# A change to a kernel

A Trainium2 kernel in raw Bass. Each change is traced through the code before it is run; then its result is given, and at the end why.

## The inputs

From the reference program:

~~~python
D_MODEL = 1024
BATCH = 1
SEQ = 512
DEPTH = 2
N_EVEN = (DEPTH + 1) // 2
N_ODD = DEPTH // 2
D_FF = 2816
MIX_WIDTH = D_MODEL
HALF = MIX_WIDTH // 2
CONV_WIDTH = 4
RG_WIDTH = HALF
RG_BLOCKS = 8
RG_BLK = RG_WIDTH // RG_BLOCKS
RG_C = 8.0
ML_HEADS = 4
ML_DH = HALF // ML_HEADS
ML_CHUNK = 64
ML_NORM_EPS = 1e-6
RK_WIDTH = HALF
RK_HEADS = 8
RK_DH = RK_WIDTH // RK_HEADS
RK_DECAY_LORA = 32
RK_A_LORA = 32
RK_G_LORA = 64
RK_NORM_EPS = 64e-5
GLA_HEADS = 4
GLA_DK = 64
GLA_DV = HALF // GLA_HEADS
GLA_GATE_LORA = 16
GLA_TAU = 16.0
GLA_CHUNK = 64
GLA_NORM_EPS = 1e-5
DEEPNORM_ALPHA = (2.0 * DEPTH) ** 0.25
DEEPNORM_BETA = (8.0 * DEPTH) ** -0.25
LN_EPS = 1e-5
EVEN_SIZES = (RG_WIDTH, RG_WIDTH, 2 * HALF, HALF, HALF, 2 * ML_HEADS)
EVEN_IN = sum(EVEN_SIZES)
RK_SIZES = (RK_WIDTH, RK_WIDTH, RK_WIDTH, RK_DECAY_LORA, RK_A_LORA, RK_G_LORA)
RK_IN = sum(RK_SIZES)
GLA_SIZES = (GLA_HEADS * GLA_DK, GLA_HEADS * GLA_DK, HALF, GLA_GATE_LORA, HALF)
GRID_W = 64
NA_KH = 8
def setup_inputs(seed=0):
    out = dict(first_inputs(seed))
    for name, value in second_inputs(seed + 1).items():
        if name != "x":
            out[name + "_2"] = value
    return out
def setup_inputs(seed=0):
    import zlib
    import numpy as np
    out = dict(_drawn_inputs(seed))
    spreads = {}
    factors = {'mem_norm_g_2': 2.716}
    for name, (base, spread) in spreads.items():
        noise = np.random.default_rng([zlib.crc32(name.encode()), seed]).standard_normal(out[name].shape)
        drawn = base * np.exp(spread * noise) if base else spread * noise
        out[name] = __import__('jax').numpy.asarray(drawn.astype(out[name].dtype))
    for name, factor in factors.items():
        out[name] = (out[name] * factor).astype(out[name].dtype)
    return out
~~~

## The kernel

This version passes the check below. Parts that the changes do not touch are left out, as marked.

~~~python
from contextlib import ExitStack, nullcontext
import numpy as np
import concourse.bass as bass
from concourse import mybir
from dataclasses import dataclass
F32 = mybir.dt.float32
F32R = mybir.dt.float32r
ALU = mybir.AluOpType
ACT = mybir.ActivationFunctionType
AX_X = mybir.AxisListType.X
P = 128
S = 512
D = 1024
KT = D // P
DEPTH = 2
DFF = 2816
FT = DFF // P
FH = FT // 2
# ... lines 19 to 22 left out
PRIME = 4
# ... lines 24 to 34 left out
class Signal:
    def __init__(self, sem, base=PRIME):
        self.sem, self.base = sem, base
    def at(self, n):
        return self.base + n
    def advance(self, n):
        self.base += n
# ... lines 42 to 62 left out
    at = 0
# ... lines 64 to 119 left out
    at, out = 0, {}
# ... lines 121 to 129 left out
        at = start[name]
# ... lines 131 to 163 left out
class Chain:
# ... lines 165 to 170 left out
    def wait(self, n=None):
        self.eng.wait_ge(self.sig.sem, self.sig.at(self.n if n is None else n))
# ... lines 173 to 192 left out
def program(nc, t):
# ... lines 194 to 196 left out
    ctx = ExitStack()
    with ctx:
        def sb(name, shape, dt=F32, scope=ctx):
            return scope.enter_context(nc.sbuf_tensor(name, shape, dt))
        signals = {}
        def signal(name):
            if name not in signals:
                signals[name] = Signal(ctx.enter_context(nc.semaphore(name)))
            return signals[name]
# ... lines 206 to 211 stand in the diff
        cols = sb("cols", [P, n_cols])
        stats = sb("stats", [P, 2, S])
        const_names = list(constants())
        consts = sb("consts", [P, 2, P])
        first_block = ExitStack()
        mixer_consts = sb("mixer_consts", [P, len(const_names) - 2, P], F32, first_block)
        two_banks = ctx.enter_context(nc.psum_tensor("banks01", [P, 2 * S], F32))
        bank = [two_banks[:, 0:S], two_banks[:, S:]]
# ... lines 220 to 223 left out
        raw_loaded = [ctx.enter_context(nc.semaphore(f"raw_loaded{s}")) for s in range(2)]
# ... lines 225 to 229 left out
        hi_ready, lo_ready, chunk_used = signal("hi_ready"), signal("lo_ready"), signal("chunk_used")
# ... lines 231 to 239 left out
        scaled, x_ready, split_ready = signal("scaled"), signal("x_ready"), signal("split_ready")
        act_ready, product_ready, rounded = signal("act_ready"), signal("product_ready"), signal("rounded")
        rest_ready, z_ready = signal("rest_ready"), signal("z_ready")
# ... lines 243 to 253 left out
        kv_values, kv_keys = signal("kv_values"), signal("kv_keys")
# ... lines 255 to 258 left out
        inverse_ready, upper_ready = signal("inverse_ready"), signal("upper_ready")
        columns_zero = signal("columns_zero")
        pool_zero, r_scaled = signal("pool_zero"), signal("r_scaled")
        conv_a, conv_b = signal("conv_a"), signal("conv_b")
        x_kept = nc.dram_tensor("x_kept", (P, KT, S), F32, kind="Internal").ap()
        x_stored = Signal(ctx.enter_context(nc.semaphore("x_stored")), 0)
# ... lines 265 to 270 stand in the diff
        def end_stage(**counts):
            for name, n in counts.items():
                signals[name].advance(n)
            stage_no[0] += 1
        def half(n0, i, u):
            return i + (n0 + u) // 2
        def fetch(sp, n0, i, u, size):
            c, s = i * 2 + (n0 + u), (n0 + u) % 2
            sp.wait_ge(lo_ready.sem, c + (PRIME - 1))
            sp.dma_start(raw[:, s, 0:size], t["weights"][c, :, 0:size]).then_inc(raw_loaded[s], 16)
        def split_hi(act, n0, i, u, size):
            c, s = i * 2 + (n0 + u), (n0 + u) % 2
            act.wait_ge(raw_loaded[s], (half(n0, i, u) + 1) * 16)
            act.wait_ge(chunk_used.sem, c + (PRIME - 1))
            act.activation(w_hi[:, s, 0:size], raw[:, s, 0:size], ACT.Copy).then_inc(hi_ready.sem, 1)
        def split_lo(dve, n0, i, u, size):
            c, s = i * 2 + (n0 + u), (n0 + u) % 2
            dve.wait_ge(hi_ready.sem, c + (PRIME + 1))
            dve.tensor_tensor(w_lo[:, s, 0:size], raw[:, s, 0:size], w_hi[:, s, 0:size].bitcast(F32),
                              ALU.subtract).then_inc(lo_ready.sem, 1)
        def for_chunks(eng, n, body, unroll=2, peel=2):
            turns = max(0, (n - peel) // unroll)
            if turns > 1:
                with eng.Fori(0, turns) as i:
                    for u in range(unroll):
                        body(i * (unroll // 2) + u // 2, u % 2)
            else:
                turns = 0
            for j in range(turns * unroll, n):
                body(j // 2, j % 2)
        def ahead(step, eng, n0, n, k):
            def body(i, u):
                if isinstance(i, int):
                    c = n0 + 2 * i + u + k
                    if c < n_chunks:
                        step(eng, c - c % 2, 0, c % 2, plan[c][1])
                else:
                    step(eng, n0 + k, i, u, plan[n0][1])
            return body
        def wide(g, k):
            return g[:, k:k + 4, :].rearrange("p a b -> p (a b)")
        def linear(pe, out, s, at, kts, hi, lo, first=True, last=True, group=True):
            wh, wl = (w_hi[:, s, :], w_lo[:, s, :]) if isinstance(s, int) else s
            for n, k in enumerate(kts):
                w = slice(at + n * P, at + n * P + P)
                pe.matmul(out, wh[:, w], hi(k), start=first and n == 0, stop=False, skip_group_check=not group)
                pe.matmul(out, wh[:, w], lo(k), start=False, stop=False, skip_group_check=not group)
                mm = pe.matmul(out, wl[:, w], hi(k), start=False, stop=last and n == len(kts) - 1,
                               skip_group_check=not group)
            return mm
# ... lines 321 to 329 left out
        def stage_block(joined=False):
# ... lines 331 to 336 left out
        with stage_block() as block:
            @block.sync
            def _(sp):
                for sig in (hi_ready, lo_ready, chunk_used):
                    sp.sem_inc(sig.sem, PRIME)
                sp.sem_inc(raw_loaded[0], 16)
# ... lines 343 to 367 left out
        HS = S // 2
        halves = (slice(0, HS), slice(HS, S))
# ... lines 370 to 496 left out
        def lead_counts():
# ... lines 498 to 500 left out
            counts = dict(lead_scaled=n, lead_shifted=n, x_ready=n, rounded=n, split_ready=n)
# ... lines 502 to 504 left out
        SHIFT = 4
        BEFORE = 6
# ... lines 507 to 511 left out
        def centre_vector(dve, n, scale, b, before=BEFORE, shift=SHIFT):
# ... lines 513 to 537 left out
        def half_stats(pe, nb, t):
# ... lines 539 to 542 left out
            pe.matmul(b[:, HS:S], const["mean_d"], nb.sq[:, 1, halves[t]], start=False, stop=True,
                      skip_group_check=True).then_inc(half_means[nb.p].sem, 1)
        def half_tiles(pe, nb, tiles, hi, lo, first, c=None):
# ... lines 546 to 578 left out
        def half_variance(dve, nb, t):
            var = half_var[nb.p]
            dve.wait_ge(var.sem, var.at(2 * t + 1))
            dve.tensor_tensor(stats[:, 0, halves[t]], bank[7 - t][:, HS:S], stats[:, 1, halves[t]],
                              ALU.subtract).then_inc(var.sem, 1)
# ... lines 584 to 589 left out
        def half_part_sum(pool, nb, t):
# ... lines 591 to 595 left out
            pool.tensor_tensor(acc, acc, X[:, KT - 2, halves[t]], ALU.add).then_inc(half_part[nb.p].sem, 1)
            pool.wait_ge(half_squared[nb.p].sem, half_squared[nb.p].at(2 * t + 1))
            pool.tensor_tensor(accq, accq, nb.sq[:, 0, halves[t]], ALU.add).then_inc(half_part[nb.p].sem, 1)
        def half_square(act, nb, t):
            act.wait_ge(half_means[nb.p].sem, half_means[nb.p].at(t + 1))
            act.activation(stats[:, 1, halves[t]], bank[7 - t][:, 0:HS], ACT.Square).then_inc(half_var[nb.p].sem, 1)
# ... lines 602 to 607 left out
        def sums_pool(pool, acc, accq, sq, n=KT - 1, shift=SHIFT):
            for k in range(1, shift):
                pool.wait_ge(z_ready.sem, z_ready.at(k + 1))
                pool.wait_ge(zsum_ready.sem, zsum_ready.at(k - 1))
                pool.tensor_tensor(acc, acc if k > 1 else X[:, 0, :], X[:, k, :], ALU.add).then_inc(zsum_ready.sem, 1)
            for k in range(1, n):
                pool.wait_ge(centred.sem, centred.at(k + 1))
                pool.wait_ge(part_ready.sem, part_ready.at(k - 1))
                pool.tensor_tensor(acc, acc if k > 1 else X[:, 0, :], X[:, k, :], ALU.add).then_inc(part_ready.sem, 1)
# ... lines 617 to 619 left out
        EARLY = dict(zsum_ready=SHIFT - 1, mean_ready=1, centred=KT - 2, square_ready=KT - 2, square_used=KT - 3,
                     part_ready=KT - 3, z_ready=KT - 2)
        LATE = dict(half_psum=2, half_shifted=2, half_centred=4, half_squared=4, half_part=4, half_means=2, half_var=4,
                    half_rstd=4)
        def swiglu(l, which):
            n0 = c_next[0]
            n1 = n0 + FT
            c_next[0] = n1 + 2 * KT
# ... lines 628 to 633 stand in the diff
                prod = sb(nm + "prod", [P, 2, S], F32, scope)
                acc, accq, sq = prod[:, 0, :], prod[:, 1, :], silu
                hi, lo = x_parts()
                joined = norm[0] is not None
                lead_tiles = 2 * KT if joined else KT
# ... lines 639 to 649 stand in the diff
                            s, j = (n0 + u) % 2, i * 2 + u
                            pe.wait_ge(lo_ready.sem, j + (PRIME + n0 + 1))
                            pe.wait_ge(product_ready.sem, product_ready.at(-1) + j)
# ... lines 653 to 661 stand in the diff
                        def down(i, v, first=False):
                            for u in range(2):
                                s = (n1 + u) % 2
                                pe.wait_ge(lo_ready.sem, i * 4 + (PRIME + n1 + 2 * v + u + 1))
# ... lines 666 to 680 stand in the diff
                            for v in range(2):
                                down(i, v)
                        shift_tensor(pe, acc)
                        g, h = (lambda k: g_hi[:, k, :]), (lambda k: g_lo[:, k, :])
                        for v in range(2):
                            pe.wait_ge(lo_ready.sem, PRIME + c6 + v + 1)
                            pe.wait_ge(z_ready.sem, z_ready.at(BEFORE - 1 + v))
                            linear(pe, bank[4 + v][:, :], (c6 + v) % 2, 0, range(FH, FT), g, h, last=False, group=False)\
                                .then_inc(chunk_used.sem, 1)
                        half_tiles(pe, nb, [((c6 + v) % 2, 0, range(0, FH)) for v in range(2)], g, h, False, c6 + 2)
# ... lines 691 to 722 stand in the diff
                                for k in range(BEFORE):
                                    square_scalar(act, k, accq, sq)
                        act.preload_act_table_set(LOG_EXP)
                        square_half(act, nb, 0, 0)
                        early_hi(act, nb, n1 + 2 * KT, 0)
                        square_half(act, nb, 0, 1)
                    @block.vector
                    def _(dve):
                        split = ahead(split_lo, dve, n0, FT, 1)
                        def rest(i, u):
                            j = i * 2 + u
                            dve.wait_ge(act_ready.sem, act_ready.at(1) + j)
# ... lines 735 to 760 stand in the diff
                        half_shift(dve, nb)
                        split2(BEFORE, 1)
                        split2(BEFORE + 1, 0)
                        half_residual(dve, nb, 0, 0)
                        half_residual(dve, nb, 0, 1)
# ... lines 766 to 786 stand in the diff
            c = c0 + j
            return linear(pe, bank[i][:, :], c % 2, (v * KT + kts[0]) * P, kts, *x_parts(), first=first, last=not first,
                          group=False)
        def mixer_out(l, begun, rest, ready):
            n0 = c_next[0]
            n = KT // 2
            c_next[0] = n0 + n
            scope = ExitStack()
            with scope:
                nm = f"o{stage_no[0]}_"
                sq = sb(nm + "sq", [P, 2, S], F32, scope)
                sums = sb(nm + "sums", [P, 2, S], F32, scope)
# ... lines 799 to 802 left out
                early = tuple((early_his[:, v, :], early_los[:, v, :]) for v in range(2))
                acc, accq = sums[:, 0, :], sums[:, 1, :]
                hi, lo = x_parts()
                nb = Boundary(l, 1, 1.0 / ALPHA, (4, 5), (None, n0 + n - 1), acc, accq, sq, 1 - norm[0].p, early, n0, False)
                with stage_block(True) as block:
# ... lines 808 to 811 left out
                    def _(pe):
                        for j in range(n):
                            u = j % 2
                            s = (n0 + u) % 2
                            pe.wait_ge(lo_ready.sem, PRIME + n0 + j + 1)
# ... lines 817 to 822 left out
                            if j < begun:
                                part_of_output(pe, n0, 2 * j, rest, False).then_inc(psum_ready.sem, 1)
                                part_of_output(pe, n0, 2 * j + 1, rest, False).then_inc(chunk_used.sem, 1)
                            else:
                                linear(pe, bank[2 * u][:, :], s, 0, range(KT), hi, lo).then_inc(psum_ready.sem, 1)
# ... lines 828 to 832 left out
                    def _(act):
                        split = ahead(split_hi, act, n0, n, 1)
# ... lines 835 to 844 left out
                    def _(dve):
                        split = ahead(split_lo, dve, n0, n, 1)
# ... lines 847 to 893 left out
                def at(kb, *shape, rows=P):
                    n = int(np.prod(shape))
                    ap = arena[0:rows, kb * 256:kb * 256 + n]
                    return ap.rearrange("p (a b) -> p a b", b=shape[-1])
# ... lines 898 to 905 left out
        def even_project(n0, at, U, QK, O, VT, fr, rate, ucol):
# ... lines 907 to 913 left out
            hi, lo = x_parts()
# ... lines 915 to 917 left out
            with stage_block(True) as block:
# ... lines 919 to 965 left out
                def _(act):
                    ch = Chain(act, act_chain)
                    split = ahead(split_hi, act, n0, n, 1)
# ... lines 969 to 1160 left out
                    def sums(h):
                        pe.wait_ge(h_ready.sem, h_ready.at(h))
                        for st in range(ST):
                            pe.wait_ge(masked.sem, masked.at(ST * h + st + 1))
                            pe.matmul(bank[4][:, span(st)], VT[:, st, h * P:(h + 1) * P], W[h % 2][:, st, span(st)],
                                      start=st == 0, stop=st == ST - 1)
                            mm = pe.matmul(bank[5][:, span(st)], const["ones"], W[h % 2][:, st, span(st)],
                                           start=st == 0, stop=st == ST - 1)
                        mm.then_inc(attended.sem, 1)
# ... lines 1170 to 1339 left out
                def at(kb, *shape, rows=P):
                    n = int(np.prod(shape))
                    ap = arena[0:rows, int(kb * 256):int(kb * 256) + n]
                    return ap if len(shape) == 1 else ap.rearrange("p (a b) -> p a b", b=shape[1])
# ... lines 1344 to 1351 left out
        def gla(n0, at, RK, one_less, OG, lora, scan_reset):
            n = ODD_TILES // 2 - 2
            C, NB, H4 = 64, S // P, 4
            NC = S // C
# ... lines 1356 to 1625 left out
        def rwkv(n0, at, RK, one_less, OG, GO, lora, reset):
            C, NB = 64, S // P
            NC = S // C
# ... lines 1629 to 1665 left out
        def rwkv_features(n0, at, RK, one_less, KD, BI, BV, GO, last, masks, kappa, lora, reset):
            C = 64
# ... lines 1668 to 2565 left out
        def post_tiles(pe, nb, tiles, hi, lo, first, c=None, used=0):
# ... lines 2567 to 2618 left out
        FINISH = dict(square_ready=SPLIT, square_used=SPLIT - 1, z_ready=SPLIT)
# ... lines 2620 to 2703 left out
        def attend(l, Q, KM, VM, o_hi, o_lo, work, factor):
            NP, NG = KT // 2, 12
# ... lines 2706 to 3193 left out
                        def g_tile(g, n):
                            def tile(k):
                                if n == 0 and k == FT - 1:
                                    pe.wait_ge(rest_ready.sem, rest_ready.at(FT))
                                return g[:, k, :]
                            return tile
# ... lines 3200 to 3251 left out
                        def body(i, u, b):
                            split(i, u)
                            taps(i, u, b)
                            round_(i + u - 1, 1 - u)
# ... lines 3256 to 3319 left out
                        def body(i, u, at):
                            split(i, u)
                            factors(i, u, at)
                            product(i + u - 1, 1 - u)
                            outer(i, u, at)
# ... lines 3325 to 3346 left out
                        def body(i, u):
                            j = i * 2 + u
                            pool.wait_ge(rounded.sem, rounded.at(2 * KT + 1) + j)
                            pool.tensor_tensor(g_lo[:, j, :], prod[:, u, :], g_hi[:, j, :].bitcast(F32),
                                               ALU.subtract).then_inc(rest_ready.sem, 1)
# ... lines 3352 to 3396 left out
        at = 64 * (b % 2)
# ... lines 3398 to 3401 left out
    tile, first = np.arange(4), np.array([0, 8, 24, 32])
# ... lines 3403 to 3408 left out
        at = np.broadcast_to(kr - r + 7, seen.shape), np.where(seen, key - col + 15, 0)
# ... lines 3410 to 3448 left out
~~~

## The check

Each version is built for the chip and then run in the instruction-level simulator with its race detector on. The run must end, and the outputs must be finite and agree with the reference within bounds. A version can fail by a data race, a semaphore race, a deadlock, NaN or inf, wrong values, a read of memory that it has not written, or a refusal by the build. The simulator fills memory that was never written with NaN and refuses most reads of bytes that still belong to an earlier tile.

## Change 1, to the kernel above

~~~diff
--- before.py
+++ after.py
@@ -206,6 +206,8 @@
         raw = sb("raw", [P, 2, CHUNK])
         w_hi = sb("w_hi", [P, 2, CHUNK], F32R)
         w_lo = sb("w_lo", [P, 2, CHUNK], F32R)
+        with ExitStack() as same_place:
+            x_turned = sb("x_turned", [P, KT, S], F32R, same_place)
         X = sb("X", [P, KT, S])
         x_hi = sb("x_hi", [P, KT, S], F32R)
         x_lo = sb("x_lo", [P, KT, S], F32R)
@@ -265,6 +267,9 @@
         x_back = Signal(ctx.enter_context(nc.semaphore("x_back")), 0)
         gate_psum, branch_ready, o_rounded, o_ready = (signal(n) for n in ("gate_psum", "branch_ready", "o_rounded", "o_ready"))
         top_ready = signal("top_ready")
+        block_hi, block_lo, block_used, block_sums = (signal(n) for n in ("block_hi", "block_lo", "block_used", "block_sums"))
+        combined, first_copied = signal("combined"), signal("first_copied")
+        t_raw, t_rounded, t_low, t_rest = (signal(n) for n in ("t_raw", "t_rounded", "t_low", "t_rest"))
         bias_loaded = [Signal(ctx.enter_context(nc.semaphore(f"bias_loaded{n}")), 0) for n in range(2)]
         groups_loaded = [Signal(ctx.enter_context(nc.semaphore(f"groups_loaded{n}")), 0) for n in range(2)]
         stage_no = [0]
@@ -628,6 +633,8 @@
             scope = ExitStack()
             with scope:
                 nm = f"f{stage_no[0]}_"
+                with ExitStack() as same_place:
+                    g_plain = sb(nm + "g_plain", [P, 2 * FT, S], F32, same_place)
                 g_hi = sb(nm + "g_hi", [P, FT, S], F32R, scope)
                 g_lo = sb(nm + "g_lo", [P, FT, S], F32R, scope)
                 silu = sb(nm + "silu", [P, 2, S], F32, scope)
@@ -639,11 +646,58 @@
                 c6 = n1 + 2 * KT - 4
                 nb = Boundary(l, which, 0.5 / ALPHA, (4, 5), (c6 + 2, c6 + 3), acc, accq, sq, 1 - norm[0].p if joined else 0,
                               tuple((wide(g_hi, k), wide(g_lo, k)) for k in (FH, FH + 4)), c6 + 2, True)
+                h0, h1 = halves
+                S0, LATE = 3, 10
+                own, other = n0 % 2, 1 - n0 % 2
+                def block4(g, k):
+                    return g[:, k:k + 2, :].rearrange("p a b -> p (a b)").rearrange("p (k t) -> p k t", t=HS)
+                def weight_block(w, j, q):
+                    at = q % 4 * 512
+                    return w[:, other if q < 4 or isinstance(j, int) and j == FT - 1 else own, at:at + 512]
+                def raw_block(u, b):
+                    return raw[:, (n0 + u) % 2, 512 * b:512 * b + 512]
+                def sum_block(m):
+                    return g_plain[:, 18 + m, :]
+                def block_source(u, q):
+                    return (raw_block(u, 2), sum_block(1), sum_block(2), sum_block(0), raw_block(u, 3), raw_block(u, 1),
+                            sum_block(3))[q]
+                T1R, T2R, T3R, T4R = X[:, 0:4, h1], X[:, 4:8, h1], block4(g_plain, 14), X[:, 4:8, h0]
+                T_RAW = {1: T2R, 2: T3R, 3: T1R, 5: T4R}
+                T_HIGH = {1: block4(g_hi, 10), 2: block4(g_hi, 12), 3: x_turned[:, 0:4, h0], 5: block4(g_hi, 16)}
+                T_LOW = {1: x_turned[:, 4:8, h1], 2: block4(g_hi, 14), 3: x_turned[:, 0:4, h1], 5: x_turned[:, 4:8, h0]}
+                U1, U2, U3 = stats[:, 1, h0], stats[:, 0, h0], stats[:, 0, h1]
+                REGIONS = (0, 1, 2, 3, 0, 2, 3)
+                def region(u, r):
+                    return bank[2 * u + r // 2][:, halves[r % 2]]
+                def used_of(j, q):
+                    return block_used.at(-6 * S0 + q + 1) + j * 6
+                def combined_of(j, n):
+                    return combined.at(-5 * S0 + n) + j * 5
                 with stage_block(True) as block:
                     @block.sync
                     def _(sp):
-                        for_chunks(sp, FT, ahead(fetch, sp, n0, FT, 2))
-                        for_chunks(sp, 2 * KT, ahead(fetch, sp, n1, 2 * KT, 2))
+                        first = ahead(fetch, sp, n0, FT, 2)
+                        second = ahead(fetch, sp, n1, 2 * KT, 2)
+                        first(0, 0)
+                        first(0, 1)
+                        if joined:
+                            for t_ in range(2):
+                                sp.wait_ge(rounded.sem, rounded.at((t_ + 1) * KT))
+                                sp.dma_start(x_kept[:, :, halves[t_]], X[:, :, halves[t_]]).then_inc(x_stored.sem, 16)
+                        with sp.Fori(1, FT // 2 - 1) as i:
+                            for u in range(2):
+                                first(i, u)
+                        for u in range(2):
+                            first(FT // 2 - 1, u)
+                        second(0, 0)
+                        sp.wait_ge(block_used.sem, used_of(FT - 1, 5))
+                        sp.dma_start(X[:, :, :], x_kept if joined else t["x"]).then_inc(x_back.sem, 16)
+                        second(0, 1)
+                        with sp.Fori(1, KT - 1) as i:
+                            for u in range(2):
+                                second(i, u)
+                        for u in range(2):
+                            second(KT - 1, u)
                     @block.tensor
                     def _(pe):
                         def gate_up(i, u):
@@ -653,9 +707,39 @@
                             linear(pe, bank[2 * u][:, :], s, 0, range(KT), hi, lo)
                             linear(pe, bank[2 * u + 1][:, :], s, KT * P, range(KT), hi, lo)\
                                 .then_inc(chunk_used.sem, 1)
+                        def block_product(j, u, q):
+                            if q == 6:
+                                pe.wait_ge(lo_ready.sem, j + (PRIME + n0 + 1))
+                            else:
+                                pe.wait_ge(block_lo.sem, block_lo.at(-6 * S0 + q + 1) + j * 6)
+                            if q == 0:
+                                pe.wait_ge(product_ready.sem, product_ready.at(-1) + j)
+                            elif q >= 4:
+                                pe.wait_ge(combined.sem, combined_of(j, q - 3))
+                            wh, wl = weight_block(w_hi, j, q), weight_block(w_lo, j, q)
+                            out = region(u, REGIONS[q])
+                            for k in range(4):
+                                if q in T_RAW:
+                                    xh, xl = T_HIGH[q][:, k, :], T_LOW[q][:, k, :]
+                                else:
+                                    kt, h = {0: (k, h0), 4: (4 + k, h0), 6: (4 + k, h1)}[q]
+                                    xh, xl = x_hi[:, kt, h], x_lo[:, kt, h]
+                                w = slice(k * P, k * P + P)
+                                pe.matmul(out, wh[:, w], xh, start=k == 0 and q < 4, stop=False, skip_group_check=True)
+                                pe.matmul(out, wh[:, w], xl, start=False, stop=False, skip_group_check=True)
+                                mm = pe.matmul(out, wl[:, w], xh, start=False, stop=k == 3, skip_group_check=True)
+                            mm.then_inc((chunk_used if q == 6 else block_used).sem, 1)
+                        def blocks_of(j, u):
+                            for q in range(7):
+                                if j is S0:
+                                    if q in (1, 2):
+                                        pe.wait_ge(t_low.sem, t_low.at(q))
+                                    elif q in (3, 5):
+                                        pe.wait_ge(t_rest.sem, t_rest.at(q // 2))
+                                block_product(j, u, q)
                         def g_tile(g, first):
                             def tile(k):
-                                if first and k in (FH - 1, FT - 2, FT - 1):
+                                if first and k >= FH - 1:
                                     pe.wait_ge(rest_ready.sem, rest_ready.at(k + 1))
                                 return g[:, k, :]
                             return tile
@@ -666,15 +750,19 @@
                                 if u == 0:
                                     pe.wait_ge(z_ready.sem, z_ready.at(-1 + v) + i * 2)
                                 linear(pe, bank[4 + v][:, :], s, 0, range(FH * u, FH * u + FH), g_tile(g_hi, first),
-                                       g_tile(g_lo, first), first=u == 0, last=u == 1).then_inc(chunk_used.sem, 1)
+                                       g_tile(g_lo, False), first=u == 0, last=u == 1).then_inc(chunk_used.sem, 1)
                         if joined:
                             lead_tensor(pe, n0)
                         else:
                             whole_lead_tensor(pe, n0)
                             gate_up(0, 1)
-                        with pe.Fori(1, FT // 2) as i:
+                        gate_up(1, 0)
+                        blocks_of(S0, 1)
+                        with pe.Fori(2, FT // 2 - 1) as i:
                             for u in range(2):
-                                gate_up(i, u)
+                                blocks_of(i * 2 + u, u)
+                        for j in (FT - 2, FT - 1):
+                            blocks_of(j, j % 2)
                         down(0, 0, first=True)
                         down(0, 1)
                         with pe.Fori(1, BEFORE // 2) as i:
@@ -691,32 +779,125 @@
                     @block.scalar
                     def _(act):
                         split = ahead(split_hi, act, n0, FT, 1)
-                        def rest(i, u):
-                            j = i * 2 + u
+                        split2 = ahead(split_hi, act, n1, 2 * KT, 1)
+                        def silu_of(j, u):
                             act.wait_ge(chunk_used.sem, j + (PRIME + n0 + 1))
                             act.wait_ge(product_ready.sem, product_ready.at(-1) + j)
                             act.activation(silu[:, u, :], bank[2 * u][:, :], ACT.Silu).then_inc(act_ready.sem, 1)
+                        def half_silu(j, u, t_):
+                            act.wait_ge(combined.sem, combined_of(j, 4 - t_))
+                            z = silu[:, u, halves[t_]]
+                            ins = act.activation(z, z, ACT.Silu)
+                            if t_ == 0:
+                                ins.then_inc(act_ready.sem, 1)
+                        def round_g(j, u):
                             act.wait_ge(product_ready.sem, product_ready.at(1) + j)
                             act.activation(g_hi[:, j, :], prod[:, u, :], ACT.Copy).then_inc(rounded.sem, 1)
-                        def body(i, u):
-                            split(i, u)
-                            rest(i, u)
+                        def late_round(j):
+                            act.wait_ge(product_ready.sem, product_ready.at(1) + j)
+                            if j < 18:
+                                act.wait_ge(block_used.sem, used_of(FT - 1, 1 if j < 12 else 2 if j < 16 else 5))
+                            else:
+                                act.wait_ge(lo_ready.sem, PRIME + n1)
+                            act.activation(g_hi[:, j, :], g_plain[:, FT + j, :], ACT.Copy).then_inc(rounded.sem, 1)
+                        def rest(i, u):
+                            silu_of(i * 2 + u, u)
+                            round_g(i * 2 + u, u)
+                        def block_high(j, u, q):
+                            if q in (0, 4, 5):
+                                act.wait_ge(raw_loaded[(n0 + u) % 2], half_loads(j, u))
+                            else:
+                                act.wait_ge(block_sums.sem, block_sums.at(-4 * S0 + (0, 2, 3, 1, 0, 0, 4)[q]) + j * 4)
+                            if j is S0:
+                                act.wait_ge(chunk_used.sem, PRIME + n0 + (2 if q < 4 else 3))
+                            elif isinstance(j, int) and j == FT - 1 and q >= 4:
+                                act.wait_ge(block_used.sem, used_of(j, q - 4))
+                            elif q == 6:
+                                act.wait_ge(chunk_used.sem, j + (PRIME + n0))
+                            else:
+                                act.wait_ge(block_used.sem, used_of(j - 1, q))
+                            act.activation(weight_block(w_hi, j, q), block_source(u, q), ACT.Copy)\
+                                .then_inc((hi_ready if q == 6 else block_hi).sem, 1)
+                        def half_loads(j, u):
+                            if isinstance(j, int):
+                                return ((n0 + j) // 2 + 1) * 16
+                            return (j - u) * 8 + ((n0 + u) // 2 + 1) * 16
+                        def copy_first(j, u):
+                            act.wait_ge(block_used.sem, used_of(j, 0))
+                            act.activation(U1, region(u, 0), ACT.Copy).then_inc(first_copied.sem, 1)
+                        def t_high(n, q):
+                            act.wait_ge(t_raw.sem, t_raw.at({1: 3, 2: 1, 3: 2, 5: 4}[q]))
+                            act.activation(T_HIGH[q], T_RAW[q], ACT.Copy).then_inc(t_rounded.sem, 1)
+                        def body(j, u, v, early):
+                            block_high(j + 1, v, 0)
+                            copy_first(j, u)
+                            if early:
+                                round_g(j - 1, v)
+                            for q in (1, 2, 3):
+                                block_high(j + 1, v, q)
+                            half_silu(j, u, 1)
+                            block_high(j + 1, v, 4)
+                            block_high(j + 1, v, 5)
+                            half_silu(j, u, 0)
+                            block_high(j + 1, v, 6)
                         if joined:
                             lead_scalar(act, n0)
-                            rest(0, 0)
-                            rest(0, 1)
+                            silu_of(0, 0)
+                            silu_of(1, 1)
+                            round_g(0, 0)
                         else:
                             whole_lead_scalar(act)
                             split(0, 0)
                             rest(0, 0)
-                            body(0, 1)
-                        with act.Fori(1, FT // 2 - 1) as i:
+                            split(0, 1)
+                            silu_of(1, 1)
+                        block_high(S0, 1, 0)
+                        round_g(1, 1)
+                        t_high(1, 2)
+                        t_high(2, 1)
+                        block_high(S0, 1, 1)
+                        t_high(3, 3)
+                        block_high(S0, 1, 2)
+                        block_high(S0, 1, 3)
+                        t_high(4, 5)
+                        silu_of(2, 0)
+                        for q in (4, 5, 6):
+                            block_high(S0, 1, q)
+                        body(S0, 1, 0, True)
+                        with act.Fori(2, LATE // 2) as i:
                             for u in range(2):
-                                body(i, u)
-                        for u in range(2):
-                            body(FT // 2 - 1, u)
-                        split2 = ahead(split_hi, act, n1, 2 * KT, 1)
-                        for_chunks(act, 2 * BEFORE, split2, peel=0)
+                                body(i * 2 + u, u, 1 - u, True)
+                        body(LATE, 0, 1, True)
+                        body(LATE + 1, 1, 0, False)
+                        with act.Fori(LATE // 2 + 1, FT // 2 - 1) as i:
+                            for u in range(2):
+                                body(i * 2 + u, u, 1 - u, False)
+                        j = FT - 2
+                        block_high(j + 1, 1, 0)
+                        copy_first(j, 0)
+                        for q in (1, 2, 3):
+                            block_high(j + 1, 1, q)
+                        half_silu(j, 0, 1)
+                        half_silu(j, 0, 0)
+                        block_high(j + 1, 1, 4)
+                        copy_first(j + 1, 1)
+                        block_high(j + 1, 1, 5)
+                        block_high(j + 1, 1, 6)
+                        split(FT // 2 - 1, 1)
+                        late_round(10)
+                        late_round(11)
+                        half_silu(FT - 1, 1, 1)
+                        late_round(12)
+                        late_round(13)
+                        half_silu(FT - 1, 1, 0)
+                        late_round(14)
+                        split2(0, 0)
+                        for j in range(15, FT):
+                            late_round(j)
+                        split2(0, 1)
+                        with act.Fori(1, BEFORE) as i:
+                            for u in range(2):
+                                split2(i, u)
                         for j in range(2 * BEFORE, 2 * KT - 1):
                             split2(j // 2, j % 2)
                             if j == 2 * BEFORE:
@@ -735,26 +916,107 @@
                             dve.wait_ge(rest_ready.sem, rest_ready.at(-1) + j)
                             dve.tensor_tensor(prod[:, u, :], silu[:, u, :], bank[2 * u + 1][:, :],
                                               ALU.mult).then_inc(product_ready.sem, 1)
-                        def body(i, u):
-                            split(i, u)
-                            rest(i, u)
+                        def block_low(j, u, q):
+                            if q == 6:
+                                dve.wait_ge(hi_ready.sem, j + (PRIME + n0 + 1))
+                            else:
+                                dve.wait_ge(block_hi.sem, block_hi.at(-6 * S0 + q + 1) + j * 6)
+                            dve.tensor_tensor(weight_block(w_lo, j, q), block_source(u, q), weight_block(w_hi, j, q).bitcast(F32),
+                                              ALU.subtract).then_inc((lo_ready if q == 6 else block_lo).sem, 1)
+                        def combine(j, u, q, g):
+                            if q == 1:
+                                dve.wait_ge(block_used.sem, used_of(j, 1))
+                                dve.wait_ge(first_copied.sem, first_copied.at(1 - S0) + j)
+                                dve.tensor_tensor(U2, U1, region(u, 1), ALU.add).then_inc(combined.sem, 1)
+                            elif q == 2:
+                                dve.wait_ge(block_used.sem, used_of(j, 2))
+                                dve.wait_ge(combined.sem, combined_of(j, 1))
+                                dve.tensor_tensor(U3, U2, region(u, 2), ALU.add).then_inc(combined.sem, 1)
+                            elif q == 3:
+                                dve.wait_ge(block_used.sem, used_of(j, 3))
+                                dve.wait_ge(combined.sem, combined_of(j, 2))
+                                dve.tensor_tensor(silu[:, u, h1], U3, region(u, 3), ALU.add).then_inc(combined.sem, 1)
+                            elif q == 5:
+                                dve.wait_ge(block_used.sem, used_of(j, 5))
+                                dve.tensor_tensor(silu[:, u, h0], U2, region(u, 2), ALU.add).then_inc(combined.sem, 1)
+                            elif q == 6:
+                                dve.wait_ge(chunk_used.sem, j + (PRIME + n0 + 1))
+                                if g is None:
+                                    dve.wait_ge(rest_ready.sem, rest_ready.at(-1) + j)
+                                out = prod[:, u, :] if g is None else g
+                                dve.tensor_tensor(out[:, h1], U2, region(u, 3), ALU.add).then_inc(combined.sem, 1)
+                                dve.wait_ge(act_ready.sem, act_ready.at(1) + j)
+                                dve.tensor_tensor(out[:, h0], silu[:, u, h0], region(u, 0), ALU.mult)
+                                dve.wait_ge(combined.sem, combined_of(j, 5))
+                                dve.tensor_tensor(out[:, h1], silu[:, u, h1], out[:, h1], ALU.mult).then_inc(product_ready.sem, 1)
+                        def body(j, u, v, early):
+                            g = None if early else g_plain[:, FT + j, :]
+                            for q in range(7):
+                                combine(j, u, q, g)
+                                block_low(j + 1, v, q)
+                        def t_split(n, q):
+                            dve.wait_ge(t_rounded.sem, t_rounded.at(n))
+                            dve.tensor_tensor(T_LOW[q], T_RAW[q], T_HIGH[q].bitcast(F32), ALU.subtract).then_inc(t_low.sem, 1)
                         if joined:
                             lead_vector(dve, n0)
-                            rest(0, 0)
-                            rest(0, 1)
                         else:
                             whole_lead_vector(dve)
-                            body(0, 0)
-                            body(0, 1)
-                        with dve.Fori(1, FT // 2 - 1) as i:
+                            split(0, 0)
+                            rest(0, 0)
+                            split(0, 1)
+                        dve.wait_ge(split_ready.sem, split_ready.at(lead_tiles))
+                        dve.wait_ge(chunk_used.sem, PRIME + n0 + 2)
+                        dve.tensor_tensor(T3R, T2R, T1R, ALU.subtract).then_inc(t_raw.sem, 1)
+                        if joined:
+                            rest(0, 0)
+                        rest(0, 1)
+                        if joined:
+                            dve.wait_ge(x_stored.sem, x_stored.at(32))
+                        dve.tensor_tensor(T1R, T1R, X[:, 0:4, h0], ALU.subtract).then_inc(t_raw.sem, 1)
+                        dve.wait_ge(t_raw.sem, t_raw.at(2))
+                        dve.tensor_tensor(T2R, T2R, T1R, ALU.subtract).then_inc(t_raw.sem, 1)
+                        dve.wait_ge(t_raw.sem, t_raw.at(3))
+                        dve.tensor_tensor(T4R, T4R, T2R, ALU.subtract).then_inc(t_raw.sem, 1)
+                        block_low(S0, 1, 0)
+                        t_split(2, 1)
+                        block_low(S0, 1, 1)
+                        t_split(1, 2)
+                        block_low(S0, 1, 2)
+                        block_low(S0, 1, 3)
+                        rest(1, 0)
+                        for q in (4, 5, 6):
+                            block_low(S0, 1, q)
+                        body(S0, 1, 0, True)
+                        with dve.Fori(2, LATE // 2) as i:
                             for u in range(2):
-                                body(i, u)
-                        for u in range(2):
-                            body(FT // 2 - 1, u)
+                                body(i * 2 + u, u, 1 - u, True)
+                        body(LATE, 0, 1, False)
+                        body(LATE + 1, 1, 0, False)
+                        with dve.Fori(LATE // 2 + 1, FT // 2 - 1) as i:
+                            for u in range(2):
+                                body(i * 2 + u, u, 1 - u, False)
+                        j = FT - 2
+                        for q in range(7):
+                            combine(j, 0, q, g_plain[:, FT + j, :])
+                            if q < 4:
+                                block_low(j + 1, 1, q)
+                        j = FT - 1
+                        last = g_plain[:, FT + j, :]
+                        block_low(j, 1, 4)
+                        combine(j, 1, 1, last)
+                        block_low(j, 1, 5)
+                        combine(j, 1, 2, last)
+                        block_low(j, 1, 6)
+                        combine(j, 1, 3, last)
+                        split(FT // 2 - 1, 1)
+                        combine(j, 1, 5, last)
+                        combine(j, 1, 6, last)
                         split2 = ahead(split_lo, dve, n1, 2 * KT, 1)
                         for n in range(BEFORE):
                             split2(n, 0)
                             split2(n, 1)
+                            if n == 0:
+                                dve.wait_ge(x_back.sem, x_back.at(16))
                             dve.wait_ge(chunk_used.sem, PRIME + n1 + 2 * n + 2)
                             centre_vector(dve, n, 0.5 / ALPHA, bank[4 + n % 2])
                         split2(BEFORE, 0)
@@ -766,21 +1028,80 @@
                         early_lo(dve, nb, n1 + 2 * KT, 0)
                     @block.gpsimd
                     def _(pool):
-                        def body(i, u):
-                            j = i * 2 + u
+                        def low_g(j, u):
                             pool.wait_ge(rounded.sem, rounded.at(lead_tiles + 1) + j)
                             pool.tensor_tensor(g_lo[:, j, :], prod[:, u, :], g_hi[:, j, :].bitcast(F32),
                                                ALU.subtract).then_inc(rest_ready.sem, 1)
+                        def late_low(j):
+                            pool.wait_ge(rounded.sem, rounded.at(lead_tiles + 1) + j)
+                            pool.tensor_tensor(g_lo[:, j, :], g_plain[:, FT + j, :], g_hi[:, j, :].bitcast(F32),
+                                               ALU.subtract).then_inc(rest_ready.sem, 1)
+                        def sums(j, u, ms):
+                            a, s1, s2, s3, s4 = raw_block(u, 2), *(sum_block(m) for m in range(4))
+                            for m in ms:
+                                if m == 0:
+                                    if isinstance(j, int):
+                                        pool.wait_ge(raw_loaded[(n0 + u) % 2], ((n0 + j) // 2 + 1) * 16)
+                                    else:
+                                        pool.wait_ge(raw_loaded[(n0 + u) % 2], (j - u) * 8 + ((n0 + u) // 2 + 1) * 16)
+                                    if j is S0:
+                                        pool.wait_ge(chunk_used.sem, PRIME + n0 + 2)
+                                    else:
+                                        pool.wait_ge(block_lo.sem, block_lo.at(-6 * S0 + 4) + (j - 1) * 6)
+                                    ins = pool.tensor_tensor(s1, raw_block(u, 0), raw_block(u, 1), ALU.add)
+                                elif m == 1:
+                                    pool.wait_ge(block_sums.sem, block_sums.at(-4 * S0 + 1) + j * 4)
+                                    ins = pool.tensor_tensor(s2, s1, a, ALU.subtract)
+                                elif m == 2:
+                                    ins = pool.tensor_tensor(s3, a, raw_block(u, 0), ALU.subtract)
+                                else:
+                                    pool.wait_ge(block_sums.sem, block_sums.at(-4 * S0 + 2) + j * 4)
+                                    if j is not S0:
+                                        pool.wait_ge(lo_ready.sem, j + (PRIME + n0))
+                                    ins = pool.tensor_tensor(s4, raw_block(u, 3), s2, ALU.subtract)
+                                ins.then_inc(block_sums.sem, 1)
+                        def t_split(n, q):
+                            pool.wait_ge(t_raw.sem, t_raw.at(4))
+                            pool.wait_ge(t_rounded.sem, t_rounded.at(n))
+                            pool.tensor_tensor(T_LOW[q], T_RAW[q], T_HIGH[q].bitcast(F32), ALU.subtract).then_inc(t_rest.sem, 1)
+                        def body(j, u, v, early):
+                            sums(j + 1, v, (3,))
+                            if early:
+                                low_g(j - 1, v)
+                            sums(j + 2, u, (0, 1, 2))
                         if joined:
                             lead_pool(pool)
                         else:
                             whole_lead_pool(pool)
-                        for_chunks(pool, FT, body)
+                        sums(S0, 1, (0, 1, 2))
+                        low_g(0, 0)
+                        sums(S0, 1, (3,))
+                        low_g(1, 1)
+                        t_split(3, 3)
+                        t_split(4, 5)
+                        sums(S0 + 1, 0, (0, 1, 2))
+                        body(S0, 1, 0, True)
+                        with pool.Fori(2, LATE // 2) as i:
+                            for u in range(2):
+                                body(i * 2 + u, u, 1 - u, True)
+                        body(LATE, 0, 1, True)
+                        body(LATE + 1, 1, 0, False)
+                        with pool.Fori(LATE // 2 + 1, FT // 2 - 1) as i:
+                            for u in range(2):
+                                body(i * 2 + u, u, 1 - u, False)
+                        sums(FT - 1, 1, (3,))
+                        for j in range(LATE, FT):
+                            late_low(j)
                         sums_pool(pool, acc, accq, sq, KT - 2)
                         half_part_sum(pool, nb, 0)
             counts = lead_counts()
             counts["rounded"] += FT
-            end_stage(act_ready=FT, product_ready=FT, rest_ready=FT, **counts, **EARLY)
+            n = FT - S0
+            end_stage(act_ready=FT, product_ready=FT, rest_ready=FT, block_hi=6 * n, block_lo=6 * n, block_used=6 * n,
+                      block_sums=4 * n, combined=5 * n, first_copied=n, t_raw=4, t_rounded=4, t_low=2, t_rest=2, **counts, **EARLY)
+            if joined:
+                x_stored.advance(32)
+            x_back.advance(16)
             norm[0] = nb
         def part_of_output(pe, c0, i, kts, first):
             j, v = divmod(i, 2)
~~~

### Trace

1. Hunks in order.
 - Allocation: `x_turned` (F32R, 16 KiB per partition) opens and closes in its own ExitStack before `X`, so it takes the place of `X`.
 - Semaphores: twelve names added (block_*, combined, first_copied, t_*, etc.).
 - swiglu head: `g_plain` [P, 44, 512] lies over `g_hi` (tiles 0..21) and `g_lo` (22..43). Helpers `block4`, `weight_block`, `raw_block`, `sum_block`, `region`, tables T_RAW/T_HIGH/T_LOW, and U1..U3 in `stats`.
 - sync: fetch loops split, X stored to `x_kept` and brought back.
 - tensor: `block_product`, seven products per chunk from j = 3, in banks 2u and 2u+1 by halves.
 - scalar: `block_high`, `copy_first`, `half_silu`, `t_high`, `late_round`.
 - vector: `block_low`, `combine`, T sums.
 - gpsimd: `sums`, `low_g`, `late_low`, `t_split`.
 - `end_stage` counts.

2. Algebra. Raw blocks of 512 columns: 0 and 1 are gate with k tiles 0..3 and 4..7; 2 and 3 are up. `sums` gives s1 = r0+r1, s2 = s1−r2, s3 = r2−r0, s4 = r3−s2. T3 = B22−B12, T1 = B12−B11, T2 = B22−T1, T4R = B21−T2. This is the seven-product scheme with rows up, gate. q0 = P1 (region 0), q1 = P6 (region 1), q2 = P7 (region 2), q3 = P5 (region 3), q4 = P2 added to region 0, q5 = −P4 added to region 2, q6 = P3 added to region 3. `combine` expects region 0 = P1+P2, region 2 = P7−P4 and region 3 = P5+P3 at the end. Under that expectation gate and up are right in both halves. The algebra closes.

3. Aliases. Does an in-place T overwrite something still needed? `t_high(3, 3)` writes X[:, 0:4, h0] after `t_raw.at(2)`, which is the subtraction that last reads it. Pool's T_LOW[3] over T1R waits `t_raw.at(4)`. T_LOW[1] over T2R is issued on VectorE after T4R, which reads T2R, though no wait covers that read. T3R in `g_hi` 14..15 becomes T_LOW[2] elementwise in place. In the joined case the first write to X waits `x_stored.at(32)`; T3R before it only reads X. The products of q0, q4 and q6 use `x_hi`/`x_lo`, which are untouched. The return DMA waits `used_of(21, 5)`, and `centre_vector` follows `x_back.at(16)`. These likely close.

4. Counts. `used_of(j, q)` = at(−18+q+1+6j): j = 3, q = 0 gives at(1); j = 10, q = 3 gives at(46), which is 42 earlier plus 4; j = 21, q = 5 gives at(114) = 6·19, and `end_stage` advances 6·19. q stops at 5 because q = 6 uses `chunk_used`. `combined_of(3, 1)` = at(1), and the last is at(95) = 5·19. `block_sums`: j = 3, m = 3 makes 4; total 76 = 4·19. The counts agree.

5. Weight slots. q0..3 sit in `other`, q4..6 in `own`, positions q%4. For j = 3 the first four wait for chunk 1 through `PRIME + n0 + 2`, the rest for chunk 2. For j = 21, q4 goes to `other` position 0 and waits `used_of(21, 0)`, its previous reader. Chunk n0+22 then goes to `own`, freed by q6 of j = 20. No overwrite.

6. Scratch. Can `copy_first(j+1)` overwrite U1 before `combine(j, 1)` read it? PE issues q4 of j only after `combined_of(j, 1)`, and q0 of j+1 follows that. Closed. U2 and U3 are written and read on VectorE with `combined` waits. `half_silu` for h0 comes after h1 on ScalarE, so `act_ready` covers both.

7. Start-up waits. Does anything wait in a ring around j = 3? ScalarE's `t_high(2, 1)` needs t_raw 3, whose VectorE chain needs `rest(0, 1)` and the X store. Those need silu of chunks 0 and 1 and `round_g(0, 0)` through pool's `low_g`, all issued earlier. `silu_of(2, 0)` precedes `rest(1, 0)`. No cycle shows in the printed order.

8. PSUM bits. `region(u, r)` is `bank[2 * u + r // 2][:, halves[r % 2]]`: regions 0 and 1 share one bank of 512 fp32 = 2 KiB, as do 2 and 3. The flag is `start=k == 0 and q < 4`. Trip j = 3, u = 1:
 - q0, k = 0, start: bits of bank 2 cleared, those of columns 0..255 set; after k = 3, region 0 = P1.
 - q1, k = 0, start: by the Trainium skill's PSUM page, `first_mm` clears the written-bits of the whole 2 KiB bank in the quadrants written, not only the output's columns. Region 0 keeps its data with its bits clear.
 - q2 starts region 2 in bank 3, then q3's start clears region 2's bits.
 - q4 writes region 0 with start=False. Bits are clear, so its first matmul overwrites P1 and the other eleven accumulate. Region 0 = P2.
 - q5 likewise leaves region 2 = −P4, losing P7. q6 finds region 3's bits set by q3 and adds correctly.
 Could another write set region 0's bits between q1 and q4? PE issues only q2 and q3, both in bank 3. ScalarE and VectorE accesses do not alter the bits. `skip_group_check=True` removes only a group check.

9. Effect. `combine` q6 multiplies by region 0 for up h0, now P2 without P1. `combine` q5 gives gate h0 = U2 − P4, without P7. U1, U2 and U3 were taken before the overwrite, so h1 stays correct. The error covers tokens 0..255 of chunks 3..21, 19 of 22 hidden tiles. The operands are finite and large terms are missing; nothing later restores them.

10. Bank sharing in time. `copy_first` reads region 0 after q0 while PE may run q1 in the same bank, as q1 waits only on `block_lo`. `combine` q2 reads region 2 while q3 may write region 3. The same PSUM page names such pairs as collisions on the chip even with disjoint columns. No bytes overlap, so a detector that goes by bytes sees ordered accesses: q4 waits `combined_of(j, 1)`, q5 waits 2, q6 waits 3, and q0 of j+2 waits for the product of j. Whether the simulator goes by bank is not shown.

11. Weighing. The lost partial sums are certain on every schedule; the bank overlap in time is possible and depends on the detector's granularity. Waits, counts and aliases hold. The forecast is a run that ends with finite, wrong outputs, with a bank conflict report the main alternative.

Verdict before the run: it gives wrong values (chance of passing: 14 in 100).

### Result

The version failed with a data race.

~~~text
PsumBankConflict: PSUM bank conflict (core 0): Activation READ(bank2) and the earlier PE WRITE(bank2) both use PSUM bank 2, partitions 0-31, and nothing orders them: the earlier instruction is PE instruction #168 and engine Activation is only synchronized with PE instructions through #156.
Prior Instruction I-442 :  PE Matmult out=[dt.float32@bank2_set+256:[[512, 128], [1, 256]]] in=[dt.float32r@f0_g_hi_set+5888:[[11264, 128], [1, 256]], dt.float32r@w_lo_set+2944:[[4096, 128], [1, 128]]] start_tensor_calc=False stop_tensor_calc=True tile_size=(128, 128) tile_position=(0, 0)  update:S[block_used]++1
Current Instruction I-1576 : ACT Activation wait:S[block_used]>=5 out=[dt.float32@stats_set+512:[[1024, 128], [1, 256]]] in=[dt.float32@bank2_set:[[512, 128], [1, 256]], 0, 1, 0] func=ActivationFunctionType.Copy  update:S[first_copied]++1
~~~

## Trying a fix

Step 10 found it: PE #168 closes `q1`, writing bank2+256; #156 closes `q0`, the last that `block_used` >= 5 covers for `copy_first`. Step 8's clearing of bits springs from the same shared bank. Each region needs its own bank, and `down` must wait for the last readers.

~~~diff
--- before.py
+++ after.py
@@ -669,5 +669,5 @@
                 REGIONS = (0, 1, 2, 3, 0, 2, 3)
                 def region(u, r):
-                    return bank[2 * u + r // 2][:, halves[r % 2]]
+                    return bank[4 * u + r][:, h0]
                 def used_of(j, q):
                     return block_used.at(-6 * S0 + q + 1) + j * 6
@@ -764,4 +764,5 @@
                         for j in (FT - 2, FT - 1):
                             blocks_of(j, j % 2)
+                        pe.wait_ge(product_ready.sem, product_ready.at(FT))
                         down(0, 0, first=True)
                         down(0, 1)
~~~

Four banks per parity separate every reader from the next product, and `q4` to `q6` add to kept bits. Chunk 3 enters banks 4 to 7 behind `product_ready.at(2)`, so behind the leads of ScalarE and VectorE; chunk 4 waits for chunk 2. The new wait keeps `down` off banks 4 and 5 until product 21, which needs nothing from `down`. The remaining risk is an SBUF race or a tolerance that the early stop hid. Chance of passing: 66 in 100.

The patched version passed the check.

The run confirms that the patched version passes; it was not run on a chip. The patch cures the fault, though neither hunk was tested alone. It gives up the overlap of `down`'s first matmuls with chunk 21's product and leaves half of each region's bank unused. "Each region needs its own bank" is too strong: waits after each reader, with no second `start` in a bank, could also serve. Forecast statements about the leads rest on left-out lines.

## Why change 1 failed

The Trainium skill's PSUM page gives the rule: two engines may not touch one bank and 32-partition quadrant unordered, even at disjoint columns. Before the change each of banks 0 to 3, which `gate_up` writes, held one output over all its columns. ScalarE and VectorE read it after the chunk's `chunk_used`, and `product_ready.at(-1) + j` kept TensorE off it until the product two chunks back was made.

On a chip the run could go wrong when the two accesses meet in time (not run): the page gives `PSUM_COLLISION`, status 1004 and wrong reads.

The trace in hindsight. Step 10 found this very pair, then discounted it: "No bytes overlap, so a detector that goes by bytes sees ordered accesses". The step left open whether the simulator goes by bank, although it had cited the page's rule by bank. Step 11 called the overlap in time possible, which holds, and kept it as the main alternative, but its "Waits, counts and aliases hold" is false of the waits. The missing order is certain from the printed waits, and it is met at chunk 3, before any output is compared. Step 10's "q1 waits only on `block_lo`" leaves out the wait for `t_low` at chunk 3, which does not follow the copy either.

Step 9's "h1 stays correct" is not safe on a chip, since U1 comes from the read that can collide. Step 8's bit clearing agrees with the skill page and was in the failing code, but the run stopped on the conflict, so its effect was not run. The patched version does not have it. Step 7 is wrong that `rest(0, 1)` and the X store need `round_g(0, 0)` through `low_g`: for chunk 1 `rest_ready.at(-1) + j` is only `rest_ready.at(0)`, the X store waits for `rounded` of the lead tiles, and `rest(1, 0)` is the first to wait for `low_g`. The counts in step 4 and the slots in step 5 hold on recount. Step 1's "twelve names added" does not: the diff adds ten signals, four `block_*`, `combined`, `first_copied` and four `t_*`.

To carry over. When a change puts more than one output into a PSUM bank on the same quadrants, check for every access, read or write, that it is ordered against each access of another engine to that bank and quadrant, whatever the columns, and that no `start` there clears the bits of a group still to be added to.
